# A change to a kernel

A Trainium2 kernel in raw Bass. Each change is traced through the code before it is run; then its result is given, and at the end why.

## The inputs

From the reference program:

~~~python
D_MODEL = 1024
BATCH = 1
SEQ = 1024
DEPTH = 1
DEC_BATCH = 8
DEC_SEQ = 4
PAST_LEN = 512
PAGE_SIZE = 128
HEAD_DIM = 64
MIX_W = D_MODEL
RW_W = MIX_W // 2
ATT_W = MIX_W - RW_W
RW_HEADS = RW_W // HEAD_DIM
ATT_HEADS = ATT_W // HEAD_DIM
IDX_HEADS = 4
IDX_DIM = 64
MAX_TOPK = 256
Q_BLOCK = 128
W_LORA = 64
A_LORA = 64
G_LORA = 128
GN_EPS = 64e-5
LN_EPS = 1e-5
D_FF = 11 * D_MODEL // 4
CONV_W = 3
NUM_BUCKETS = 32
MAX_DISTANCE = 128
DEEPNORM_ALPHA = (2 * DEPTH) ** 0.25
DEEPNORM_BETA = (8 * DEPTH) ** -0.25
SHIFT_COLS = 3 * RW_W + W_LORA + A_LORA + G_LORA
ATT_COLS = 3 * ATT_W + IDX_HEADS * IDX_DIM + IDX_DIM + IDX_HEADS
IN_COLS = SHIFT_COLS + ATT_COLS
kernel_name = 'rwkv7_dsa_hybrid_step'
~~~

The reference program's inputs, by name, type and shape:

~~~text
x_prompt: float32 [1, 1024, 1024]
x_sample: float32 [8, 4, 1024]
cache_k: float32 [1, 40, 128, 8, 64]
cache_v: float32 [1, 40, 128, 8, 64]
cache_kidx: float32 [1, 40, 128, 64]
page_table: int32 [8, 4]
state_wkv: float32 [1, 8, 8, 64, 64]
state_shift: float32 [1, 8, 1, 1792]
state_conv: float32 [1, 8, 2, 2816]
rel_bias: float32 [32, 8]
w_in: float32 [1, 1024, 3652]
shift_mu: float32 [1, 1792]
rw_w0: float32 [1, 512]
rw_w_up: float32 [1, 64, 512]
rw_a0: float32 [1, 512]
rw_a_up: float32 [1, 64, 512]
rw_g_up: float32 [1, 128, 512]
rw_k_k: float32 [1, 512]
rw_k_a: float32 [1, 512]
rw_r_k: float32 [1, 8, 64]
rw_gn_g: float32 [1, 512]
rw_gn_b: float32 [1, 512]
w_out: float32 [1, 1024, 1024]
ln1_g: float32 [1, 1024]
ln1_b: float32 [1, 1024]
ffn_w_up: float32 [1, 1024, 5632]
ffn_conv_w: float32 [1, 3, 2816]
ffn_conv_b: float32 [1, 2816]
ffn_w_down: float32 [1, 2816, 1024]
ln2_g: float32 [1, 1024]
ln2_b: float32 [1, 1024]
~~~

## The kernel

This version passes the check below. Parts that the changes do not touch are left out, as marked.

~~~python
import math
from contextlib import ExitStack
import numpy as np
import concourse.bass as bass
from concourse import mybir
F32 = mybir.dt.float32
F16 = mybir.dt.float16
I32 = mybir.dt.int32
U32 = mybir.dt.uint32
ALU = mybir.AluOpType
ACT = mybir.ActivationFunctionType
AX = mybir.AxisListType
P = 128
DM = 1024
# ... lines 15 to 18 left out
KT = DM // P
D = 64
H = 8
HP = H // 2
# ... lines 23 to 51 left out
G0 = CO0 + 1700
# ... lines 53 to 78 left out
FIRST_ITEM = {12: (("derive", 0),), 22: (("place", 0), ("lmix", 0)), 23: (("lmix", 1), ("lshift", 0)),
              24: (("lshift", 1), ("ltanh", 0), ("scale", 0, 0)), 25: (("ltanh", 1), ("scale", 0, 1), ("shift", 0, 0)),
              26: (("square", 0), ("scale", 0, 2), ("shift", 0, 1)), 27: (("ss", 0), ("ln", 0), ("shift", 0, 2)),
              28: (("norm", 0), ("gate", 0)), 29: (("scan", 0), ("exp", 0, 0), ("exp", 0, 1)), 30: (("km", 0), ("fin", 0, 0)),
              31: (("fin", 0, 1), ("fin", 0, 2))}
# ... lines 84 to 133 left out
        for h in range(IH):
            b.add(("index", j, k0, h), "act")
            if (n, h) == WI_STEP:
                b.add(("wi", 0), "act")
        if n in BIAS_STEPS:
            b.add(BIAS_STEPS[n], "act")
    for k in range(2):
        b.add(("sindex", k), "act")
    b.add(("row", SL_V, 0), "act")
    token_rows(SL_V, "act", 1, 0, lambda: [b.add(("sisum", k), "dve") for k in range(2)])
    token_rows(SL_V + 1, "act")
    for s in range(SL_Q, SL_RW + 6):
        cols(s)
    cols(SL_RW + 6, (0,))
    for kind, u in att_order():
        if kind == "col":
            b.add(("col", SL_RW + 6, 1, u), "act")
            b.last_of_slab[SL_RW + 6] = len(b.by) - 1
            continue
        if kind == "rw":
            rw_step_banks(b, *u)
            continue
        if kind[0] == "s":
            sample_banks(b, kind, u)
            continue
        j, hp = UNITS[u]
        if kind == "lg":
            for q in range(1 if j < 4 else 2):
                for h in (2 * hp, 2 * hp + 1):
                    b.add(("lg", j, h, q), "dve")
        if kind == "pt":
            for h in (2 * hp, 2 * hp + 1):
                for q in range(len(blocks4(j))):
                    b.add(("pt", j, h, q), pt_by(j, h, q))
        if kind == "av":
            b.add(("av", j, hp), "dve")
    rw_banks(b)
    late_banks(b, cols, token_rows)
    return b
def sample_banks(b, kind, g):
    if kind == "slogits":
        for k in (1, 0):
            b.add(("slg", g, k), "dve")
    if kind == "sprobs":
        for k in range(2):
            b.add(("spt", g, k), "act")
    if kind == "svalues":
        b.add(("sav", g), "act")
    if kind == "sheads":
        b.add(("sat", g), "act")
NI = 2 * HP
# ... lines 185 to 197 stand in the diff
             (3, "bo"): ("zout",), (2, "gh"): ("zvar",), (2, "exp", 0): ("zrstd",), (3, "lx", 3): ("zfo",), (3, "tl", 1): ("zmxl",)}
RW_DRAIN = (
    ("lp", "b", 3), ("ch", "c", 1), ("rstd", "d"), ("ch", "c", 2), ("lx", "b", 3), ("ch", "c", 3), ("lp", "b", 4), ("ch", "c", 4), ("zg", "d"),
    ("fo", "d", 0), ("fo", "d", 1), ("fo", "d", 2), ("ch", "c", 5), ("lx", "b", 4), ("ch", "c", 6), ("lp", "b", 5), ("mxl", "d"), ("y", "c"),
    ("ch", "c", 7), ("lx", "b", 5), ("cen", "c"), ("wz", "b"), ("var", "c"), ("gh", "b"), ("ry", "b"), ("ch", "b", 0), ("rstd", "c"),
    ("ch", "b", 1), ("split", "", 0), ("ch", "b", 2), ("ch", "b", 3), ("ch", "b", 4), ("ch", "b", 5), ("ch", "b", 6), ("fo", "c", 0), ("fo", "c", 1),
    ("y", "b"), ("split", "", 1), ("zg", "c"), ("fo", "c", 2), ("cen", "b"), ("mxl", "c"), ("ch", "b", 7), ("out", "b", 0), ("var", "b"),
    ("out", "b", 1), ("rstd", "b"), ("zg", "b"), ("out", "b", 2), ("out", "b", 3), ("out", "b", 4), ("fo", "b", 0), ("fo", "b", 1),
    ("fo", "b", 2), ("mxl", "b"))
def rw_order():
    steps = []
    for k in range(1, NI + 1):
        items = {"p": k, "a": k - 1, "b": k - 2, "c": k - 3, "d": k - 4}
        for kind, who, *x in RW_PERIOD:
            if who == "z0":
                if k == 1:
                    steps.append((kind, 0))
                continue
            first = k == 1 and who == "a" and kind in ("fin", "norm", "exp", "km")
            if not 0 <= items[who] < NI or first:
                continue
            steps.append((kind, items[who], *x))
            steps += [(name, 0) for name in RW_SAMPLE.get((k, kind, *x), ())]
    first = [n for n, step in enumerate(RW_PERIOD) if step == RW_DRAIN[0]][0]
    items = {"a": NI, "b": NI - 1, "c": NI - 2, "d": NI - 3}
    for kind, who, *x in RW_PERIOD[:first]:
        if who in ("b", "c", "d"):
            steps.append((kind, items[who], *x))
    for kind, who, *x in RW_DRAIN:
        steps.append((kind, *x) if kind == "split" else (kind, items[who], *x))
    return steps
RW_BANKS = {
    "gate": (("zw", "act"), ("za", "act")), "ss": (("ss", "dve"),), "bo": (("bo", "dve"),), "bv": (("bv", "act"),),
    "am": (("am", 0, "act"), ("am", 1, "act")), "wz": (("wz", 0, "act"), ("wz", 1, "act")),
    "gh": (("gr", 0, "dve"), ("gr", 1, "dve"), ("h", 0, "dve"), ("h", 1, "dve")),
    "ry": (("y0", 0, "act"), ("y0", 1, "act")),
    "y": (("y", "dve"),), "cen": (("cen", "act"),), "var": (("var", "act"),), "zg": (("zg", "dve"),),
    "zgate": (("zzw", "dve"), ("zza", "dve"), ("zzg", "act")), "zsquare": (("zss", "dve"),), "zbo": (("zbo", "dve"),),
    "ztl": (("ztl", "act"),), "zsm": (("zsm", "dve"), ("zam", "dve")), "za2": (("za2", "act"), ("zbv", "act")),
    "zx": (("zx", "dve"),), "zwt": (("zwt", 0, "act"), ("zwt", 1, "act"), ("zz", "act")),
    "zws": (("zws", 0, "dve"), ("zws", 1, "dve")), "zy": (("zys", "act"), ("zyu", 0, "dve"), ("zyu", 1, "dve")),
    "zload": tuple(("zload", c, "act") for c in range(HP)), "zout": tuple(("zout", c, "act") for c in range(HP)),
    "zst": tuple(("zst", c, "dve") for c in range(HP)), "zcen": (("zcen", "act"),), "zvar": (("zvar", "act"),)}
def rw_step_banks(b, kind, i, *x):
    for name, *y, by in RW_BANKS.get(kind, ()):
        b.add((name, i, *y), by)
    if kind == "ch":
        b.add(("ch", i, *x), "dve")
    if kind == "tl":
        b.add(("tl", i, *x), "act")
    if kind == "sm":
        for h in range(2):
            b.add(("sm", i, *x, h), "dve")
    if kind == "lp":
# ... lines 252 to 254 left out
    if kind == "lx":
# ... lines 256 to 357 left out
def rconstants():
# ... lines 359 to 361 left out
    before, upto = j < t, j <= t
# ... lines 363 to 367 left out
    c["cen"] = (np.eye(P) - (r[:, None] // D == r[None, :] // D) / D).astype(f)
# ... lines 369 to 380 left out
def step_kernel(nc, i, o):
    ctx = ExitStack()
    with ctx:
# ... lines 384 to 387 left out
        def words(at, *shape):
            n = int(np.prod(shape))
            a = arena[:, at:at + n]
            if len(shape) == 2:
                return a.rearrange("p (a b) -> p a b", b=shape[1])
            if len(shape) == 3:
                return a.rearrange("p (a b c) -> p a b c", b=shape[1], c=shape[2])
            if len(shape) == 4:
                return a.rearrange("p (a b c d) -> p a b c d", b=shape[1], c=shape[2], d=shape[3])
            return a
# ... lines 398 to 405 left out
        MXH = [halves(MX0 + q * half, KT // 2, TOK) for q in range(2)]
        MXL = [halves(MX0 + q * half + half // 2, KT // 2, TOK) for q in range(2)]
# ... lines 408 to 410 left out
        UP0 = G0 + TOK * HSPILL
        HB = [G0 + TOK * h_slot(f) for f in range(FT)]
# ... lines 413 to 422 left out
        TF = [words(G0 + 4 * TH2 * q, 4, TH2) for q in range(3)]
        cursor = [CO0]
        def const(*shape):
            at = cursor[0]
            cursor[0] += int(np.prod(shape))
            assert cursor[0] <= G0
# ... lines 429 to 439 left out
        MU, W0, A0, KKP, KAP, RKP, GNG, GNB = (
# ... lines 441 to 453 left out
        QT = words(G0, HP, TOK)
        KTT = words(G0 + HP * TOK, HP, TOK)
        VT = words(G0 + 2 * HP * TOK, TQ + 1, H * D)
        IX0 = G0 + 2 * HP * TOK + (TQ + 1) * H * D
# ... lines 458 to 469 left out
        XF = words(G0, KT, TOK)
        OHT = words(G0 + KT * TOK, 3 * P)
        OHS = words(G0 + KT * TOK + 3 * P, NT, LS)
        RBI = words(G0 + KT * TOK + 3 * P + NT * LS, NT, H * NT)
        RBW = words(G0 + KT * TOK + 3 * P + NT * LS + NT * H * NT, H, P)
        BST = words(IX0, H, 3 * P)
        assert H * 3 * P <= NIX and KT * TOK + 3 * P + NT * LS + NT * H * NT + H * P <= IX0 - G0
        KIP = words(G0 + HP * TOK, NB // 2, PAST)
        QIB = words(G0 + HP * TOK + NB // 2 * PAST, NB // 2, 2 * NT * IH)
        SRL = words(G0 + HP * TOK + NB // 2 * PAST + P, LS)
# ... lines 480 to 510 left out
        freed = {"act": sem("freed_by_act"), "dve": sem("freed_by_dve")}
# ... lines 512 to 546 left out
        def emptied(eng, name):
            n = plan.number(name)
            eng.wait_ge(freed[plan.by[n]], plan.nth[n])
# ... lines 550 to 554 left out
        wkv_out, wkvs_out, rconsts_in, rawl_in, raw_in, zr_in, s_in, lowrank_in, mx_ready = (sem(n) for n in (
            "wkv_out", "wkvs_out", "rconsts_in", "rawl_in", "raw_in", "zr_in", "s_in", "lowrank_in", "mx_ready"))
# ... lines 557 to 667 left out
            if kind == "sheads" and g == 1:
                dve.wait_ge(aos_hi, 1)
                dve.scalar_tensor_tensor(MXL[1][:, :, T:TOK], AOS, XS, MXH[1][:, :, T:TOK], ALU.mult,
                                         ALU.subtract).then_inc(aos_lo, 1)
        def sample_queries(dve, link):
            dve.wait_ge(slab_lo, SL_OUT)
            link(dve.memset(QBD, 0.0))
            for hp in range(HP):
                for s2 in range(2):
                    s, h = slice(D * s2, D * s2 + D), 2 * hp + s2
                    last = dve.tensor_copy(QBD[s, :, hp, NT * h:NT * h + NT],
                                           QT[s, hp, T:TOK].rearrange("p (b t) -> p b t", t=NT))
            last.then_inc(qbd_ready, 1)
        def page_numbers(sp, r):
            at = [PG * (4 * (r % 2) + q) + g for q in range(4) for g in range(PG)]
            return [sp.value_load(PTB[0:1, n:n + 1], min_val=0, max_val=NPOOL - 1) for n in at]
        def load_pages(sp, r, q, pages):
            for g in range(PG):
                page = pages[PG * q + g]
                dst, cache = (SKB[q][:, g], i["kcache"]) if r < 2 else (SVB[q][:, g], i["vcache"])
                src = cache[bass.ds(page, 1)]
                src = src.rearrange("a p h s -> (a p) h s") if r < 2 else src.rearrange("a p n -> (a p) n")
                sp.dma_start(dst, src).then_inc(pages_in[q], 16)
        cursor = [WR0]
        def region(*shape):
            at = cursor[0]
            cursor[0] += int(np.prod(shape))
            return words(at, *shape)
        KS, RS, THA, SG = (region(HT) for _ in range(4))
        assert cursor[0] == WR0 + SW
        LOR = region(2, UC)
        KRB = region(3, HT)
        ONES2 = region(P)
        DCC = region(HP, 2 * TQ)
        assert cursor[0] <= WR0 + 3 * SW
        RAWL = words(cursor[0], 2, UC + 1)
        LL, E2, TM, TM2, KK = (region(HT) for _ in range(5))
        assert 2 * (UC + 1) <= 5 * HT
        RAW = region(3, HT + 1)
        VS, BE, GA = (region(HT) for _ in range(3))
        EX = region(8, C + 1)
        assert cursor[0] <= CO0
        KM = words(XT0 + 7680, HT)
        RESET = arena[:, XT0 + 7680 + HT:XT0 + 7680 + HT + HT // 2].bitcast(mybir.dt.bfloat16)
        assert 7680 + HT + HT // 2 <= KT * TOK
        WAUP = words(MX0 + half - 2 * TOK // 2, H * D)
        X1E = 5
        cursor[0] = G0 + X1E * DM
        YS, SQ, YC, RSTD, FO, GS, HD, RT = (region(HT) for _ in range(8))
        NORM = [(YS, SQ, YC, RSTD, FO)] * (NI - 1) + [tuple(words(XT0 + HT * n, HT) for n in range(5))]
# ... lines 718 to 724 stand in the diff
        ZTL = region(2, 3, D)
        assert cursor[0] <= END, cursor[0] - END
        SETS = (XT0, SET1)
        SM = [words(a, 8, 4, C) for a in SETS]
        TL = [words(a + 2048, 4, 3, P) for a in SETS]
        AM = [words(a + 3584, 8, C) for a in SETS]
        AL = [[words(a + 4096 + 512 * n, 8, C) for n in range(2)] for a in SETS]
        WZ = [words(a + 4096, 8, P) for a in SETS]
        TI = [words(a + 5120, 4, 2, C) for a in SETS]
        XI = [words(a + 5632, 8, C) for a in SETS]
        PP = [words(a + 6144, 2, 4, C // 2) for a in SETS]
        KB = [words(a + 6656, 8, 2, D) for a in SETS]
        GS3, HD3 = (a.rearrange("p (n i) -> p n i", i=D) for a in (GS, HD))
        RT3 = RT.rearrange("p (k t) -> p k t", t=P)
        cursor[0] = G0
        ZX = region(12, NS)
        ZE1, ZSQ, ZBE, ZGA, ZBON, ZGG, ZY, ZYC, ZRS, ZFO = (region(HP, NS) for _ in range(10))
        ZKR = region(HP, 2, NS)
        ZSM = region(2, 4, NS)
        ZAMS, ZIN, ZA2, ZXI = (region(2, NS) for _ in range(4))
        ZKB = region(2, 2, D)
        ZWT = region(2, 2, NS)
        ZZ = region(2, D)
        assert cursor[0] <= G0 + X1E * DM - 2048
        XZ = words(G0 + X1E * DM - 2048, HP, NB // 2, P)
        ZUE, ZVE = (words(G0 + X1E * DM - 2048 + 1024 * k, 2, NB * D) for k in range(2))
        SZ = words(G0 + X1E * DM, HP, NB * D)
        cursor[0] = SET1
        ZR, ZP = (region(12, NS) for _ in range(2))
        ZA = region(8, NS)
        ZLL, ZE2, ZE3, ZN, ZKK, ZKM = (region(HP, NS) for _ in range(6))
        ZRES = arena[:, cursor[0]:cursor[0] + HP * NS // 2].bitcast(mybir.dt.bfloat16)
        assert cursor[0] + HP * NS // 2 <= SET1 + 7680
        def rcon(name, *shape):
            at, n = RCONST_AT[name]
            a = RC[:, at:at + n]
            return a.rearrange("p (a b) -> p a b", b=shape[1]) if len(shape) == 2 else a
        MSM, ML, EYE2 = rcon("msm"), rcon("ml", 5, C), rcon("eye2")
        CEN, ZMSK, ZAM, EYE32, BSEL = (rcon(n) for n in ("cen", "zmsk", "zam", "eye32", "bsel"))
        BOTH = (slice(0, D), slice(D, P))
        flat = lambda a: a.rearrange("p a b -> p (a b)")
        per_entry = lambda a: a.rearrange("p (b i) -> p b i", i=D)
        kr_pair = lambda i: KRB[:, 0:2 + i % 2:1 + i % 2, :]
        def changed(a, l):
            return a.rearrange("p (n x m) -> p n x m", x=2, m=1 << l)[:, :, 1, :]
        def sampled(a):
            return a[:, T:UC].rearrange("p (b x) -> p b x", x=NT + 1)[:, :, 1:]
        def rw_raw_dma(sp, i):
            c, g = divmod(i, 2)
            for n, t in enumerate((c, 4 + c, 8 + c)):
                if g == 0:
                    sp.dma_start(RAW[:, n, 1:HT + 1], prw[t, :, 0:HT]).then_inc(raw_in, 16)
                else:
                    sp.dma_start(RAW[:, n, :], prw[t, :, HT - 1:T]).then_inc(raw_in, 16)
        def rw_first_sync(sp):
            emptied(sp, ("sat", 1))
            sp.wait_ge(aos_lo, 1)
            sp.wait_ge(outs_done, 16 * outs[0])
            sp.wait_ge(v_out, 32)
            for n in range(2):
                sp.dma_start(RAWL[:, n, 1:T + 1], prw[12 + n, :, 0:T]).then_inc(rawl_in, 16)
                sp.dma_start(RAWL[:, n, T + 1:UC + 1].rearrange("p (b x) -> p b x", x=NT + 1)[:, :, 1:],
                             prw[12 + n, :, T:TOK].rearrange("p (b t) -> p b t", t=NT)).then_inc(rawl_in, 16)
            rw_raw_dma(sp, 0)
            sp.dma_start(WAUP[0:D, :], i["w_up"]).then_inc(lowrank_in, 16)
            sp.dma_start(WAUP[D:P, :], i["a_up"]).then_inc(lowrank_in, 16)
            at, n = RCONST_AT["ones2"]
            sp.dma_start(ONES2, i["rconsts"][:, at:at + n]).then_inc(ones2_in, 16)
            sp.wait_ge(shifted, 3)
            rw_raw_dma(sp, 1)
        def rw_sync(sp, load_slab):
            sp.wait_ge(heads_lo, len(UNITS))
            n = RCONST_AT["msm"][1]
            sp.dma_start(RC[:, 0:n], i["rconsts"][:, 0:n]).then_inc(masks_in, 16)
            sp.dma_start(ZR, prw[0:12, :, T:TOK].rearrange("t p n -> p t n")).then_inc(zr_in, 16)
            sp.dma_start(GUP, i["g_up"]).then_inc(gup_in, 16)
            sp.dma_start(RC[:, n:], i["rconsts"][:, n:]).then_inc(rconsts_in, 16)
            state = lambda a, c, k, h: a[c].rearrange("(b k h o) i j -> k h (o i) b j", b=NB // 2, k=2, h=2)[k, h]
            for c in range(HP):
                for k, h in ((k, h) for k in range(2) for h in range(2)):
                    sp.dma_start(XZ[BOTH[k], c, :, D * h:D * h + D], state(i["wkv"], c, k, h)).then_inc(s_in, 16)
            def resid_tile(t):
                sp.dma_start(X1[:, t, :], i["x"][P * t:P * t + P]).then_inc(resid_in, 16)
            for n in range(2, NI):
                sp.wait_ge(shifted, 3 * n)
                rw_raw_dma(sp, n)
                if n == 3:
                    emptied(sp, ("zout", 0, HP - 1))
                    for c in range(HP):
                        for k, h in ((k, h) for k in range(2) for h in range(2)):
                            sp.dma_start(state(o["wkv_s"], c, k, h), XZ[BOTH[k], c, :, D * h:D * h + D]).then_inc(wkvs_out, 16)
                if n == 4:
                    sp.wait_ge(wkvs_out, 16 * 4 * HP)
                    sp.wait_ge(z_done, 1)
                if 4 <= n < NI:
                    sp.wait_ge(filled, plan.number(("y0", n - 3, 1)) + 1)
                    resid_tile(n - 4)
                if n >= 5 and n % 2 == 1:
                    c = (n - 5) // 2
                    emptied(sp, ("ch", 2 * c + 1, 7))
                    sp.dma_start(o["wkv_p"][c], ST[:, 2 * TQ, :]).then_inc(wkv_out, 16)
            sp.wait_ge(p_done, NI)
            emptied(sp, ("bo", NI - 1))
            sp.wait_ge(filled, plan.number(("y0", NI - 2, 1)) + 1)
            load_slab(SL_OUT)
            emptied(sp, ("x", NI - 1, 1, 1))
            sp.wait_ge(filled, plan.number(("x", NI - 1, 3, 1)) + 1)
            load_slab(SL_OUT + 1)
            emptied(sp, ("x", NI - 1, 2, 1))
            for t in range(NI - 4, X1E):
                resid_tile(t)
            for c in range(2, HP):
                emptied(sp, ("ch", 2 * c + 1, 7))
                sp.dma_start(o["wkv_p"][c], ST[:, 2 * TQ, :]).then_inc(wkv_out, 16)
        def rw_tensor(pe, mm, out_halves):
            low = {"zw": (BOTH[0], 0, WAUP), "za": (BOTH[1], 0, WAUP), "zg": (slice(0, P), 1, GUP)}
            def low_rank(i, name):
                (s, q, up), c = low[name], i // 2
                b = open_bank(pe, (name, i))
                mm(b[:, :], up[s, P * c:P * c + P], LOR[s, q, HT * (i % 2):HT * (i % 2) + HT], True, True).then_inc(filled, 1)
            def gate(i):
                if i == 0:
                    pe.wait_ge(lowrank_in, 32)
                    pe.wait_ge(lor_ready, 2)
                low_rank(i, "zw")
                low_rank(i, "za")
            def channel_sums(name, i, lhs, rhs, n=HT):
                b = open_bank(pe, (name, i))
                mm(b[:, 0:n], lhs, rhs, True, True).then_inc(filled, 1)
            def ss(i):
                if i == 0:
                    pe.wait_ge(ones2_in, 16)
                pe.wait_ge(sq_ready, i + 1)
                channel_sums("ss", i, ONES2, TM)
            def bo(i):
                pe.wait_ge(rk_ready, i + 1)
                channel_sums("bo", i, ONES2, TM)
            def tl(i, blk):
                if blk == 0:
                    pe.wait_ge(p_done, i + 1)
                b = open_bank(pe, ("tl", i, blk))
                for n, a in enumerate((KRB[:, 0, :], VS, BE, GA)):
                    last = nc.tensor.transpose(b[:, P * n:P * n + P], a[:, P * blk:P * blk + P], IDN)
                last.then_inc(filled, 1)
            def score_products(i, bp):
                bs = [open_bank(pe, ("sm", i, bp, h)) for h in range(2)]
                for k in range(2):
                    for m in range(2):
                        t = slice(P * (2 * bp + k) + C * m, P * (2 * bp + k) + C * m + C)
                        for a, c0 in ((BE, 0), (GA, 2 * C)):
                            for h in range(2):
                                last = mm(bs[h][BOTH[m], 4 * C * k + c0:4 * C * k + c0 + 2 * C], a[BOTH[h], t],
                                          kr_pair(i)[BOTH[h], :, t], True, True)
                                if (k, m, c0) == (1, 1, 2 * C):
                                    last.then_inc(filled, 1)
            def am(i):
                bs = [open_bank(pe, ("am", i, h)) for h in range(2)]
                for k in range(4):
                    for m in range(2):
                        t = slice(P * k + C * m, P * k + C * m + C)
                        for h in range(2):
                            last = mm(bs[h][BOTH[m], C * k:C * k + C], KRB[BOTH[h], 0, t], BE[BOTH[h], t], True, True)
                            if (k, m) == (3, 1):
                                last.then_inc(filled, 1)
            units = [(k, h) for h in range(2) for k in range(4)]
            def bv(i):
# ... lines 891 to 893 left out
                emptied(pe, ("tl", i, 3))
# ... lines 895 to 900 left out
            def level_products(i, l):
# ... lines 902 to 908 left out
                else:
                    emptied(pe, ("am", i, 1))
# ... lines 911 to 936 left out
            def wz(i):
# ... lines 938 to 940 left out
                for q in range(2):
                    b = open_bank(pe, ("wz", i, q))
# ... lines 943 to 951 left out
            def gh(i):
                w, t = WZ[i % 2], TL[i % 2]
                emptied(pe, ("wz", i, 1))
# ... lines 955 to 988 left out
            def ch(i, n):
# ... lines 990 to 993 left out
                else:
                    emptied(pe, ("ch", i, n - 1) if n else ("ch", i - 1, 7))
                b = open_bank(pe, ("ch", i, n))
# ... lines 997 to 999 left out
            def y(i):
                emptied(pe, ("gr", i, 1))
                emptied(pe, ("ch", i, 6))
# ... lines 1003 to 1008 left out
            def cen(i):
                emptied(pe, ("y", i))
                channel_sums("cen", i, CEN, NORM[i][0])
            def var(i):
                emptied(pe, ("cen", i))
                channel_sums("var", i, ONES2, NORM[i][1])
            def zg(i):
                low_rank(i, "zg")
# ... lines 1017 to 1021 left out
            def zgate(_):
                pe.wait_ge(gup_in, 16)
                for name in ("zw", "za", "zg"):
# ... lines 1025 to 1152 left out
            steps = {"gate": gate, "ss": ss, "bo": bo, "tl": tl, "sm": score_products, "am": am, "bv": bv, "lp": level_products,
                     "lx": level_update, "wz": wz, "gh": gh, "ry": ry, "ch": ch, "y": y, "cen": cen, "var": var, "zg": zg, "out": out,
# ... lines 1155 to 1160 left out
        def rw_scalar(act, link, split):
# ... lines 1162 to 1173 left out
            def scale(i, n):
                c = i // 2
                dst, slot, tile = ((KS, 1, 4 + c), (RS, 0, c), (VS, 2, 8 + c))[n]
# ... lines 1177 to 1180 left out
                if n == 2 and i:
                    act.wait_ge(filled, plan.number(("tl", i - 1, 3)) + 1)
                act.activation(dst, RAW[:, slot, 1:HT + 1], ACT.Copy, scale=OMMU[:, tile:tile + 1]).then_inc(scaled, 1)
            def gate(i):
# ... lines 1185 to 1191 left out
            def square(i):
                act.wait_ge(shifted, 3 * i + 1)
                if i:
                    act.wait_ge(filled, plan.number(("bo", i - 1)) + 1)
# ... lines 1196 to 1203 left out
            def ln(i):
# ... lines 1205 to 1208 left out
            def tl(i, blk):
# ... lines 1210 to 1213 left out
                b = wait_job(act, ("tl", i, blk))
                act.activation(KB[i % 2][:, blk:8:4, 0, :], b[:, 0:P].rearrange("p (h i) -> p h i", h=2), ACT.Copy)
                act.activation(flat(TL[i % 2][:, blk, :, :]), b[:, P:512], ACT.Copy).then_inc(freed["act"], 1)
            def am(i):
                for h in range(2):
                    b = wait_job(act, ("am", i, h))
# ... lines 1220 to 1229 left out
            def wz(i):
                for q in range(2):
                    b = wait_job(act, ("wz", i, q))
# ... lines 1233 to 1239 left out
            def cen(i):
                if i:
                    emptied(act, ("zg", i - 1))
                b = wait_job(act, ("cen", i))
                act.activation(NORM[i][1], b[:, :], ACT.Square)
                act.activation(NORM[i][2], b[:, :], ACT.Copy).then_inc(freed["act"], 1)
            def var(i):
                b = wait_job(act, ("var", i))
                act.activation(NORM[i][3], b[:, :], ACT.Ln, bias=GNEPS, scale=1.0 / D).then_inc(freed["act"], 1)
            def rstd(i):
                emptied(act, ("var", i))
                act.activation(NORM[i][3], NORM[i][3], ACT.Exp, scale=-0.5).then_inc(rstd_ready, 1)
            def fo(i, n):
                if n < 2:
                    return
                emptied(act, ("zg", i))
                act.activation(MXH[0][:, i // 2, HT * (i % 2):HT * (i % 2) + HT], NORM[i][4], ACT.Copy, scale=XS).then_inc(fo_hi, 1)
# ... lines 1257 to 1314 left out
            steps = {"lmix": lmix, "ltanh": ltanh, "scale": scale, "gate": gate, "square": square, "exp": exp, "ln": ln, "norm": norm, "tl": tl, "am": am, "bv": bv,
                     "lp": level_products, "wz": wz, "ry": ry, "cen": cen, "var": var, "rstd": rstd, "fo": fo,
                     "zgate": zgate, "zexp": zexp, "zln": zln, "split": wsplit, "ztl": ztl, "za2": za2, "zwt": zwt,
                     "zy": zy, "zcen": zcen, "zvar": zvar, "zrstd": zrstd, "zfo": zfo, "zload": zload, "zout": zout}
            def step(kind, *at):
                if kind in steps:
                    steps[kind](*at)
            return step
        def rw_vector(dve, link):
            def derive(_):
                dve.tensor_scalar(OMMU, MU, -1.0, 1.0, ALU.mult, ALU.add)
                dve.tensor_scalar(W0H, W0, 0.5, None, ALU.mult)
                dve.tensor_scalar(A0H, A0, 0.5, None, ALU.mult)
                dve.tensor_scalar(KAPH, KAP, 0.5, None, ALU.mult)
                dve.tensor_scalar(OMKAH, KAP, -0.5, 1.0, ALU.mult, ALU.add)
                dve.memset(GNEPS, GN_EPS).then_inc(derived_ready, 1)
                link(dve.memset(RESET, 1.0))
                link(dve.memset(RESET[:, 0:HT:C], 0.0))
            def place(_):
                dve.wait_ge(rawl_in, 64)
                dve.memset(EX[:, :, 0:1], 1.0)
                for n in range(2):
                    dve.memset(RAWL[:, n, 0:1], 0.0)
                    last = dve.tensor_copy(RAWL[:, n, T + 1:UC + 1:NT + 1], SSH[:, 12 + n, :])
                last.then_inc(state_placed, 1)
            def lshift(n):
                r = RAWL[:, n, :]
                dve.wait_ge(state_placed, 1)
                dve.wait_ge(lor_scaled, n + 1)
                dve.scalar_tensor_tensor(LOR[:, n, :], r[:, 0:UC], MU[:, 12 + n:13 + n], LOR[:, n, :], ALU.mult,
                                         ALU.add).then_inc(lor_shifted, 1)
            def ltanh(n):
                if n == 1:
                    dve.wait_ge(lor_tanh, 1)
                    dve.tensor_scalar(LOR[:, 1, :], LOR[:, 1, :], 0.5, 0.5, ALU.mult, ALU.add).then_inc(lor_ready, 1)
            def shift(i, n):
                c = i // 2
                dst, slot, tile = ((KS, 1, 4 + c), (RS, 0, c), (VS, 2, 8 + c))[n]
                if n == 0 and i % 2 == 0:
                    link(dve.memset(RAW[:, :, 0:1], 0.0))
                dve.wait_ge(scaled, 3 * i + n + 1)
                dve.scalar_tensor_tensor(dst, RAW[:, slot, 0:HT], MU[:, tile:tile + 1], dst, ALU.mult, ALU.add).then_inc(shifted, 1)
            def ss(i):
                b = wait_job(dve, ("ss", i))
                dve.tensor_scalar(TM2, b[:, :], 1e-24, None, ALU.max).then_inc(freed["dve"], 1)
            def scan(i):
                dve.wait_ge(gates_ready, i + 1)
                dve.tensor_tensor_scan(LL, RESET, SG, 0.0, ALU.mult, ALU.add).then_inc(ll_ready, 1)
            def km(i):
                c = slice(i // 2, i // 2 + 1)
                emptied(dve, ("za", i))
                dve.wait_ge(shifted, 3 * i + 3)
                link(dve.tensor_scalar(KM, THA, KAPH[:, c], OMKAH[:, c], ALU.mult, ALU.add))
                link(dve.tensor_tensor(KM, KM, KS, ALU.mult))
# ... lines 1369 to 1375 stand in the diff
                v3 = lambda a: a.rearrange("p (n t) -> p n t", t=C)
                if n == 0:
                    dve.wait_ge(norm_ready, i + 1)
                    dve.wait_ge(exp_ready, i + 1)
                    if i:
                        dve.wait_ge(filled, plan.number(("am", i - 1, 1)) + 1)
                    dve.scalar_tensor_tensor(KK, KS, KKP[:, c:c + 1], TM2, ALU.mult, ALU.mult)
                    link(dve.tensor_tensor(GA, KM, E2, ALU.mult))
                if n == 1:
                    if i >= 2:
                        emptied(dve, ("gr", i - 2, 1))
                    dve.scalar_tensor_tensor(BE, THA, 1.0, KK, ALU.add, ALU.mult)
                    link(dve.tensor_tensor(v3(KRB[:, 1 + i % 2, :]), v3(RS), e1, ALU.mult))
                if n == 2:
                    dve.tensor_tensor(v3(KRB[:, 0, :]), v3(KK), e3, ALU.mult)
                    dve.tensor_copy(DCC[:, c, 8 * g:8 * g + 8], EX[:, :, C])
                    dve.scalar_tensor_tensor(BE, BE, 0.5, E2, ALU.mult, ALU.mult).then_inc(p_done, 1)
            def score_products(i, bp):
                if (i, bp) == (0, 0):
                    dve.wait_ge(masks_in, 16)
                for h in range(2):
                    b = wait_job(dve, ("sm", i, bp, h))
                    u = 4 * h + 2 * bp
                    dve.tensor_tensor(SM[i % 2][:, u:u + 2, :, :].rearrange("p u a b -> p u (a b)"),
                                      b.rearrange("p (u n) -> p u n", u=2), bc(MSM, 2), ALU.mult).then_inc(freed["dve"], 1)
            def xi(i):
                x = XI[i % 2]
                if i == 0:
                    dve.wait_ge(rconsts_in, 16)
                emptied(dve, ("sm", i, 1, 1))
                dve.tensor_tensor(x, bc(EYE2, 8), SM[i % 2][:, :, 0, :], ALU.add).then_inc(xi_ready, 1)
            def level_update(i, l):
                m = 1 << l
                if l == 1:
                    dve.wait_ge(xi_ready, i + 1)
                for e in range(2):
                    own = XI[i % 2][:, e:8:2, :].rearrange("p w (n x m) -> p w n x m", x=2, m=m)[:, :, :, 1, :]
                    b = wait_job(dve, ("x", i, l, e))
                    new = b[:, 0:4 * 32].rearrange("p (w n m) -> p w n m", w=4, m=m)
                    dve.tensor_tensor(own, own, new, ALU.subtract).then_inc(freed["dve"], 1)
            def gh(i):
                c, g = divmod(i, 2)
                r0 = KRB[:, 1 + i % 2, :].rearrange("p (k t) -> p k t", t=P)
                for m in range(2):
                    b = wait_job(dve, ("gr", i, m)).rearrange("p (k x) -> p k x", x=2 * C)
                    dve.tensor_tensor(GS3[:, m:8:2], b[:, :, C:2 * C], bc(EYE2, 4), ALU.add)
                    dve.tensor_tensor(RT3[:, :, C * m:C * m + C], b[:, :, 0:C], r0[:, :, C * m:C * m + C],
                                      ALU.add).then_inc(freed["dve"], 1)
                if i:
                    emptied(dve, ("ch", i - 1, 7))
                for m in range(2):
                    b = wait_job(dve, ("h", i, m))
                    dve.tensor_tensor(HD3[:, m:8:2], b[:, 0:256].rearrange("p (a b) -> p a b", b=D),
                                      bcl(DCC[:, c, 8 * g + m:8 * g + 8:2], D), ALU.mult).then_inc(freed["dve"], 1)
                if g == 0:
                    dve.memset(ST[:, 0, :], 0.0).then_inc(st0_ready, 1)
            def ch(i, n):
                c, g = divmod(i, 2)
                if n == 0:
                    emptied(dve, ("h", i, 1))
                if (g, n) == (1, 7) and c:
                    dve.wait_ge(wkv_out, 16 * c)
                b = wait_job(dve, ("ch", i, n))
                dve.scalar_tensor_tensor(ST[:, 8 * g + n + 1, :], b[:, 0:D], DCC[:, c, 8 * g + n:8 * g + n + 1], HD3[:, n, :], ALU.mult,
                                         ALU.add).then_inc(freed["dve"], 1)
            def y(i):
                emptied(dve, ("y0", i, 1))
                if i == 0:
                    emptied(dve, ("zout", 0, HP - 1))
                b = wait_job(dve, ("y", i))
                dve.tensor_tensor(NORM[i][0], b[:, :], Y0.rearrange("p a b c -> p (a b c)"), ALU.add).then_inc(freed["dve"], 1)
            def fo(i, n):
                c = slice(i // 2, i // 2 + 1)
                _, _, YC, RSTD, FO = NORM[i]
                if n == 0:
# ... lines 1451 to 1457 stand in the diff
            def mxl(i):
                t = slice(HT * (i % 2), HT * (i % 2) + HT)
                if i == 4:
                    dve.wait_ge(filled, plan.number(("za", NI - 1)) + 1)
                dve.wait_ge(fo_hi, i + 1)
                link(dve.scalar_tensor_tensor(MXL[0][:, i // 2, t], NORM[i][4], XS, MXH[0][:, i // 2, t], ALU.mult, ALU.subtract))
            wide = lambda a: bcl(a, NS)
            ZR4, ZP4 = (a.rearrange("p t (b x) -> p t b x", x=NT) for a in (ZR, ZP))
            RZ, KZ, VZ = ZX[:, 0:4], ZX[:, 4:8], ZX[:, 8:12]
            def zshift(_):
                link(dve.memset(ZRES, 1.0))
                link(dve.memset(ZRES[:, 0:HP * NS:NT], 0.0))
                dve.wait_ge(zr_in, 16)
                for k in range(1, NT):
                    dve.tensor_copy(ZP4[:, :, :, k], ZR4[:, :, :, k - 1])
                link(dve.tensor_copy(ZP4[:, :, :, 0], SSH[:, 0:12, :]))
                link(dve.tensor_tensor(ZP, ZP, ZR, ALU.subtract))
                link(dve.tensor_tensor(ZP, ZP, wide(MU[:, 0:12]), ALU.mult))
                link(dve.tensor_tensor(ZX, ZP, ZR, ALU.add))
            def zgate(_):
                b = wait_job(dve, ("zzw", 0))
                dve.tensor_tensor(ZA[:, 0:4], b[:, 0:P].rearrange("p (c t) -> p c t", t=NS), wide(W0), ALU.add).then_inc(freed["dve"], 1)
                b = wait_job(dve, ("zza", 0))
                dve.tensor_tensor(ZA[:, 4:8], b[:, 0:P].rearrange("p (c t) -> p c t", t=NS), wide(A0), ALU.add).then_inc(freed["dve"], 1)
            def zscan(_):
                dve.wait_ge(zg_ready, 1)
                link(dve.tensor_tensor_scan(flat(ZLL), ZRES, flat(ZA[:, 0:4]), 0.0, ALU.mult, ALU.add))
                dve.tensor_tensor(ZE3, ZLL, ZA[:, 0:4], ALU.subtract).then_inc(zll_ready, 1)
                link(dve.tensor_tensor(ZKK, KZ, wide(KKP), ALU.mult))
                dve.tensor_tensor(ZSQ, ZKK, ZKK, ALU.mult).then_inc(zsq_ready, 1)
            def zsquare(_):
                b = wait_job(dve, ("zss", 0))
                dve.tensor_scalar(flat(ZN), b[:, 0:P], 1e-24, None, ALU.max).then_inc(freed["dve"], 1)
            def zkm(_):
                link(dve.tensor_tensor(ZKM, ZA[:, 4:8], wide(KAP), ALU.mult))
                link(dve.tensor_tensor(ZKM, ZKM, wide(OMKA), ALU.add))
                dve.tensor_tensor(ZSQ, RZ, wide(RKP), ALU.mult)
                link(dve.tensor_tensor(ZKM, ZKM, KZ, ALU.mult))
                dve.tensor_tensor(ZSQ, ZSQ, ZKM, ALU.mult).then_inc(zrk_ready, 1)
            def zbo(_):
                b = wait_job(dve, ("zbo", 0))
                dve.tensor_tensor(ZBON, b[:, 0:P].rearrange("p (c t) -> p c t", t=NS), VZ, ALU.mult).then_inc(freed["dve"], 1)
            def zfin(_):
                dve.wait_ge(zexp_ready, 1)
                link(dve.tensor_tensor(ZKK, ZKK, ZN, ALU.mult))
                link(dve.tensor_tensor(ZBE, ZKK, ZA[:, 4:8], ALU.mult))
                dve.tensor_tensor(ZKR[:, :, 0, :], ZKK, ZE3, ALU.mult)
                dve.tensor_tensor(ZKR[:, :, 1, :], RZ, ZE1, ALU.mult)
                dve.tensor_tensor(ZBE, ZBE, ZE2, ALU.mult)
                dve.tensor_tensor(ZGA, ZKM, ZE2, ALU.mult).then_inc(zp_done, 1)
            def zsm(_):
# ... lines 1509 to 1544 left out
            def zfo(_):
                dve.wait_ge(zr_ready, 1)
                link(dve.tensor_tensor(ZFO, ZYC, ZRS, ALU.mult))
                link(dve.tensor_tensor(ZFO, ZFO, wide(GNG), ALU.mult))
# ... lines 1549 to 1555 left out
            steps = {"derive": derive, "place": place, "lshift": lshift, "ltanh": ltanh, "shift": shift, "ss": ss, "scan": scan, "km": km, "bon": bon, "fin": fin, "sm": score_products, "xi": xi,
                     "lx": level_update, "gh": gh, "ch": ch, "y": y, "fo": fo, "mxl": mxl, "zshift": zshift, "zgate": zgate,
                     "zscan": zscan, "zsquare": zsquare, "zkm": zkm, "zbo": zbo, "zfin": zfin, "zsm": zsm, "zx": zx, "zws": zws, "zy": zy, "zst": zst,
# ... lines 1559 to 1563 left out
        def rw_gpsimd(pool, split):
            def mask(i, l):
                pool.tensor_tensor(AL[i % 2][l % 2], AM[i % 2], bc(ML[:, l - 1, :], 8), ALU.mult).then_inc(al_ready[i % 2], 1)
            def am(i):
                if i == 0:
                    pool.wait_ge(rconsts_in, 16)
                emptied(pool, ("am", i, 1))
# ... lines 1571 to 1579 left out
            def wsplit(n):
                if n == 1:
                    emptied(pool, ("y", NI - 1))
# ... lines 1583 to 1588 left out
            steps = {"am": am, "lp": level_products, "split": wsplit, "zwt": zwt}
# ... lines 1590 to 1593 left out
        X1 = words(G0, TQ + 1, DM)
        LN1P = words(G0 + (TQ + 1) * DM, 2, DM)
        PARTO = words(G0 + (TQ + 3) * DM, 2, SLAB)
# ... lines 1597 to 1606 left out
        Y2 = words(XT0, TQ, DM)
        Y2S = words(UB0, DM)
        LN2P = words(UB0 + DM, 2, DM)
        PARTD = words(UB0 + 3 * DM, 2, SLAB)
        assert (TQ + 3) * DM + 2 * SLAB <= UB0 - G0 and 3 * DM + 2 * SLAB <= 4 * UPW
        assert UB0 + 4 * UPW + 2 * TOK + FT * 2 * (NB + 1) + 24 <= END and (HSPILL - 8) * TOK <= UB0 - UP0
        x1d = nc.dram_tensor("x1d", [TOK, DM], F32, kind="Internal").ap()
# ... lines 1614 to 1635 left out
        def late_sync(sp, load_slab):
            emptied(sp, ("ch", NI - 1, 7))
            sp.dma_start(X1[:, X1E:TQ, :], i["x"][P * X1E:T].rearrange("(t p) n -> p t n", p=P)).then_inc(resid_in, 16)
            sp.dma_start(X1[0:NS, TQ, :], i["x"][T:TOK]).then_inc(resid_in, 16)
            load_slab(SL_OUT + 2)
            sp.dma_start(LN1P.rearrange("p a b -> p (a b)"), i["ln1"].broadcast_to([P, 2 * DM])).then_inc(ln1_in, 16)
# ... lines 1642 to 1667 left out
            sp.dma_start(LN2P.rearrange("p a b -> p (a b)"), i["ln2"].broadcast_to([P, 2 * DM])).then_inc(ln2_in, 16)
# ... lines 1669 to 1676 left out
        def late_tensor(pe, mm, rows, cols, sample_part, sample_sum, token_rows, out_halves):
            pe.wait_ge(mx_ready, 1)
            mxl, mxh = (lambda k: MXL[k // 4][:, k % 4]), (lambda k: MXH[k // 4][:, k % 4])
            out_halves(SL_OUT, range(0, 4), range(OUT_EARLY))
            token_rows(SL_OUT, mxl, mxh, PARTO[:, 0, :], OUT_EARLY)
            rows(SL_OUT + 1, mxl, mxh, ts=(0,))
            token_rows(SL_OUT + 1, mxl, mxh, PARTO[:, 1, :])
            for kind, t in ln1_order():
                if kind == "part":
                    sample_part(SL_OUT + 2, mxl, mxh)
                    sample_part(SL_OUT + 3, mxl, mxh)
# ... lines 1688 to 1696 left out
                if kind == "row":
                    rows(SL_OUT + 2, mxl, mxh, ts=(t,))
                    rows(SL_OUT + 3, mxl, mxh, ts=(t,))
# ... lines 1700 to 1922 left out
        def layer_norm(dve, link, x, done, par):
            tn = x.shape[0]
            dve.bn_stats(LNS[0:tn, 0:6], x[:, 0:DM // 2])
            link(dve.bn_stats(LNS[0:tn, 6:12], x[:, DM // 2:DM]))
# ... lines 1927 to 1932 left out
        def late_vector(dve, link):
            dve.wait_ge(resid_in, 16 * X1E)
# ... lines 1935 to 1944 left out
            for n, first in ((0, OUT_EARLY), (1, 1)):
# ... lines 1946 to 1948 left out
                dve.wait_ge(resid_in, 16 * (X1E + 2))
# ... lines 1950 to 2123 left out
            dve.wait_ge(resid_in, 16 * (X1E + 4))
# ... lines 2125 to 2454 left out
            def link(ins):
                chain[0] += 1
                ins.then_inc(act_chain, 1)
                act.wait_ge(act_chain, chain[0])
# ... lines 2459 to 2586 left out
            def link(ins):
                chain[0] += 1
                ins.then_inc(dve_chain, 1)
                dve.wait_ge(dve_chain, chain[0])
# ... lines 2591 to 2817 left out
def lay_out(v):
    w = {k: np.asarray(a) for k, a in v.items()}
    x = np.concatenate([w["x_prompt"][0], w["x_sample"].reshape(NS, DM)])
# ... lines 2821 to 2869 left out
OUTS = {"kt": (P, HP, TOK), "kit": (D, TOK), "v": (TOK, H * D), "prw": (RWT, P, TOK), "wkv_p": (HP, P, D), "wkv_s": (HP, P, 8, D),
        "y": (TOK, DM), "conv": (P, FT, 2 * (NB + 1))}
def assemble(got):
# ... lines 2873 to 2877 left out
    out = (got["y"][None, :T], got["y"][T:].reshape(NB, NT, DM),
# ... lines 2879 to 2896 left out
~~~

## The check

Each version is built for the chip and then run in the instruction-level simulator with its race detector on. The run must end, and the outputs must be finite and agree with the reference within bounds. A version can fail by a data race, a semaphore race, a deadlock, NaN or inf, wrong values, a read of memory that it has not written, or a refusal by the build. The simulator fills memory that was never written with NaN and refuses most reads of bytes that still belong to an earlier tile.

## Change 1, to the kernel above

~~~diff
--- before.py
+++ after.py
@@ -185,13 +185,12 @@
 HT = T // 2
 RW_PERIOD = (
     ("exp", "a", 1), ("lp", "b", 3), ("norm", "a"), ("km", "a"), ("ch", "c", 1), ("rstd", "d"), ("lx", "b", 3), ("fin", "a", 0),
-    ("ch", "c", 2), ("lp", "b", 4), ("zg", "d"), ("bo", "a"), ("fin", "a", 1), ("fin", "a", 2),
-    ("fo", "d", 0), ("fo", "d", 1), ("fo", "d", 2), ("bon", "a"), ("scale", "p", 0), ("ch", "c", 3),
-    ("tl", "a", 0), ("tl", "a", 1), ("lx", "b", 4), ("shift", "p", 0), ("mxl", "d"), ("scale", "p", 1), ("ch", "c", 4), ("tl", "a", 2),
+    ("ch", "c", 2), ("lp", "b", 4), ("bo", "a"), ("fin", "a", 1), ("fin", "a", 2), ("bon", "a"), ("scale", "p", 0), ("ch", "c", 3),
+    ("tl", "a", 0), ("tl", "a", 1), ("lx", "b", 4), ("shift", "p", 0), ("scale", "p", 1), ("ch", "c", 4), ("tl", "a", 2),
     ("tl", "a", 3), ("lp", "b", 5), ("shift", "p", 1), ("sm", "a", 0), ("ch", "c", 5), ("zshift", "z0"), ("sm", "a", 1), ("lx", "b", 5),
-    ("am", "a"), ("scale", "p", 2), ("shift", "p", 2), ("gate", "p"), ("ch", "c", 6), ("wz", "b"), ("xi", "a"), ("square", "p"),
+    ("am", "a"), ("scale", "p", 2), ("shift", "p", 2), ("gate", "p"), ("ch", "c", 6), ("wz", "b"), ("xi", "a"), ("square", "p"), ("fo", "d", 0), ("fo", "d", 1), ("zg", "d"), ("fo", "d", 2),
     ("zgate", "z0"), ("bv", "a"), ("y", "c"), ("ch", "c", 7), ("lp", "a", 1), ("ss", "p"),
-    ("ln", "p"), ("cen", "c"), ("lx", "a", 1), ("zscan", "z0"), ("scan", "p"), ("gh", "b"), ("var", "c"),
+    ("ln", "p"), ("cen", "c"), ("lx", "a", 1), ("mxl", "d"), ("zscan", "z0"), ("scan", "p"), ("gh", "b"), ("var", "c"),
     ("lp", "a", 2), ("zsquare", "z0"), ("zln", "z0"), ("exp", "p", 0), ("ry", "b"), ("ch", "b", 0), ("lx", "a", 2), ("zkm", "z0"))
 RW_SAMPLE = {(2, "lp", 3): ("zexp", "zbo"), (2, "lx", 3): ("zfin",), (2, "bo"): ("ztl",), (2, "bon"): ("zsm",), (2, "fin", 2): ("zload",), (2, "tl", 1): ("za2",),
              (2, "tl", 3): ("zx",), (2, "sm", 1): ("zwt",), (2, "am"): ("zws",), (2, "xi"): ("zy",), (2, "bv"): ("zst",), (2, "lp", 1): ("zcen",),
@@ -718,7 +717,9 @@
         SET1 = cursor[0]
         cursor[0] += 7680
         ST = region(2 * TQ + 1, D)
-        BON = region(3, HT)
+        BON3 = region(3, HT)
+        fourth = [words(G0 + (X1E - 1) * DM, HT), KM]
+        BON = [BON3[:, i % 4, :] if i % 4 < 3 else fourth[i // 4] for i in range(NI)]
         Y0 = region(4, 2, C)
         RC = region(N_RCONST)
         GUP = region(H * D)
@@ -1369,7 +1370,9 @@
                 dve.scalar_tensor_tensor(TM, RS, RKP[:, c], KM, ALU.mult, ALU.mult).then_inc(rk_ready, 1)
             def bon(i):
                 b = wait_job(dve, ("bo", i))
-                dve.tensor_tensor(BON[:, i % 3, :], b[:, :], VS, ALU.mult).then_inc(freed["dve"], 1)
+                if i == 3:
+                    dve.wait_ge(wkvs_out, 16 * 4 * HP)
+                dve.tensor_tensor(BON[i], b[:, :], VS, ALU.mult).then_inc(freed["dve"], 1)
             def fin(i, n):
                 c, g = divmod(i, 2)
                 e1, e3 = EX[:, :, 1:C + 1], EX[:, :, 0:C]
@@ -1451,7 +1454,7 @@
                     dve.wait_ge(rstd_ready, i + 1)
                     link(dve.tensor_tensor(FO, YC, RSTD, ALU.mult))
                 if n == 1:
-                    link(dve.scalar_tensor_tensor(FO, FO, GNG[:, c], BON[:, i % 3, :], ALU.mult, ALU.add))
+                    link(dve.scalar_tensor_tensor(FO, FO, GNG[:, c], BON[i], ALU.mult, ALU.add))
                 if n == 2:
                     b = wait_job(dve, ("zg", i))
                     dve.scalar_tensor_tensor(FO, FO, GNB[:, c], b[:, :], ALU.add, ALU.mult).then_inc(freed["dve"], 1)
~~~

### Trace

1. The hunks, in the diff's order.
 - `RW_PERIOD`: `zg d` and `fo d 0,1,2` move from before `bon a` to after `square p`, now in the order `fo 0, fo 1, zg, fo 2`. `mxl d` moves to after `lx a 1`. This touches the PSUM job order, `freed["dve"]`, `rstd_ready` and `fo_hi`.
 - Allocation: `BON` of 3 slots becomes `BON3` plus `fourth = [words(G0 + (X1E - 1) * DM, HT), KM]`, selected per item.
 - `bon`: a new `dve.wait_ge(wkvs_out, 16 * 4 * HP)` at i == 3, and the destination is `BON[i]`.
 - `fo` n == 1: reads `BON[i]`.

2. Slots. NI = 8 and HT = 512. Items 0, 1, 2 take BON3 slots 0, 1, 2. Item 3 takes G0+4096..4608. Items 4, 5, 6 take slots 0, 1, 2, and item 7 takes `KM`. The list runs over `range(NI)`, and `fourth[i // 4]` gives 0 for item 3 and 1 for item 7. The comprehension's `i` does not rebind the input dictionary `i`. `KM` is assigned above this line. `BON3` reserves the same 1536 words, so every later region keeps its address. Each slice is [128, 512] fp32 in SBUF, legal as a VectorE output and input.

3. Are four slots needed, and enough? In period k, bon runs for item k-1 and fo for item k-4, with bon first. At k = 4, bon(3) precedes fo(0,1), so a ring of three would overwrite item 0. With the new list bon(3) goes to the spare words. bon(4) at k = 5 writes slot 0, after fo(0,1) at k = 4. At k = 8, bon(7) writes KM while item 4 in slot 0 is still to be read by fo(4,1). In the drain, fo(5), fo(6) and fo(7) read slot 1, slot 2 and KM. No live slot is overwritten by another bon.

4. Item 3's words. `XZ = words(G0 + X1E * DM - 2048, HP, NB // 2, P)` starts at G0+3072 with 4*4*128 = 2048 words, ending at G0+5120; its c = 2 part is exactly 4096..4608. `ZVE` starts at G0+4096 too. The last use of XZ is the DMA out, `sp.dma_start(state(o["wkv_s"], c, k, h), XZ[...]).then_inc(wkvs_out, 16)`: 4 c times 4 = 16 DMAs, total 256. The new wait is 16*4*4 = 256, the full sum, so no partial count can meet it. By the Trainium skill's DMA page the full increment means that the data has landed, hence the source has been read. The same DMAs follow `emptied(sp, ("zout", 0, HP - 1))`, so zout's ScalarE writes are ordered as well. ZUE and ZVE share bytes with XZ and must be finished when zout refills it.

5. Can that wait hang? SP reaches the DMAs after `sp.wait_ge(shifted, 9)`, whose last increment is shift(2,2) in period 2, and after zout, queued at (3, "bo"). VectorE reaches bon(3) in period 4. It even waits for `emptied(dve, ("zout", 0, HP - 1))` in y(0) at period 3. SP's n = 2 trip wants shifted 6. Nothing before the DMAs on SP needs bon(3) or a later VectorE step. No cycle.

6. Who next writes G0+4096..4608? `X1 = words(G0, TQ + 1, DM)` puts tile 4 there. The loop `4 <= n < NI` loads tiles 0..3, up to G0+4096 exactly. Tile 4 comes from `for t in range(NI - 4, X1E)` after `emptied(sp, ("x", NI - 1, 2, 1))`. That release is VectorE's lx(7,2) at the end of period 8. fo(3,1) is in period 7, earlier on VectorE. Its result is also waited for by `link`. Sample buffers from `ZX` on stay below G0+3072 by their assert. Closed.

7. KM as BON[7]. In period 8, VectorE writes KM in km(7), reads it for TM, and reads it in fin(7,0) under `link(dve.tensor_tensor(GA, KM, E2, ALU.mult))`. bon(7) follows fin(7,2), so the old value is dead and its last read is waited for. No km(8) exists: km runs for item k-1, k ends at NI, and the drain has no km. Each set ends at offset 7680 (`KB` at 6656 plus 1024), and KM starts at 7680; RESET starts after KM. NORM[7] takes XT0..2560. `Y2 = words(XT0, TQ, DM)` covers KM, but is a product of the late phase. `late_tensor` begins with `pe.wait_ge(mx_ready, 1)`; the lines that raise it, and the body of wsplit, are left out. The printed ones show no write to XT0+7680 before fo(7,1).

8. Does the `freed["dve"]` numbering still match? `emptied` counts by plan order, so VectorE must free in job order. `bo` is freed in bon; between them stand only fin 1 and 2, with no VectorE bank, and zload on ScalarE at k = 2. `zg` is freed in fo(d,2), the very next step. Neither pair is crossed by a VectorE release. At k = 2 the ztl between bo and bon is freed by ScalarE. Closed.

9. Deadlock through the moved group. fo(d,0) waits rstd_ready i+1, raised by rstd d early in the same period. PE's zg follows wz b, whose drains stand earlier on ScalarE. ScalarE's fo(d,2) waits `emptied(act, ("zg", i))`, then VectorE's mxl waits `fo_hi`, i+1, which that copy gives. Every wait points to a step earlier in the shared order, or to the same step on the engine upstream. cen(c) wants `emptied(act, ("zg", i - 1))`, item d: its fo 2 precedes cen. For d = 4 mxl also waits for za(7), filled by gate p at k = 7, before WAUP's words are overwritten in period 8. Fine.

10. NORM buffers shared by items 0..6. cen(c) writes SQ and YC only after zg(d) is emptied, hence after fo(d,0) read YC. var(c) writes RSTD behind PE's `emptied(pe, ("cen", i))`, also later. y(c) writes YS on VectorE after fo(d,0) met rstd d, which lies behind cen and var of item d. FO is rewritten by fo(d+1,0) only in the next period, after mxl(d) waited for the ScalarE copy and linked. FO's chain from fo 0 to fo 1 to fo 2 is linked. The Trainium skill's VectorE page warns that its DRAIN does not protect a same-engine read after write; the links here do.

11. Did removing the group take an ordering from others? ScalarE's fo(d,2) used to stall on VectorE work behind fin(a), just before `scale p 0` overwrites KS. Lines 1177 to 1180, where scale may wait, are partly left out. But in periods 2 and 3 item d is negative, so the passing order had no fo there and scale still had to be ordered against fin and bon. The same steps run in every period, so the order does not rest on fo. The jobs from bo to tl 3 are also the same as before, as zg stood before bo.

12. Drain. `RW_DRAIN[0]` is ("lp","b",3), found at index 1 as before. The drain gives item 5 its own rstd, zg, fo and mxl. Item 4 finishes within period 8. No step is doubled or lost, and the total count per period is unchanged.

13. Weighing. No fault was found in the printed lines. The riskiest access is bon(3)'s write over XZ; `dve.wait_ge(wkvs_out, 16 * 4 * HP)` closes it, and tile 4's wait closes its end of life. Second is KM's long life into the drain, resting partly on unseen late code. The forecast is that it passes.

Verdict before the run: it passes the check (chance of passing: 86 in 100).

### Result

The version passed the check. It also gave the right result on a Trainium2 chip.

## Why change 1 passed

A near version deadlocked:

~~~text
DeadlockException: Deadlock detected!
simulate(): machine quiescent with 53 timeline(s) still parked — deadlock:
  core 0 I-1213: parked on SemWait { wait: SyncWait { sync_type: semaphore, id: 121, ant_name: Some("freed_by_dve"), wait_mode: sem_ge_imm, wait_value: Some(425), wait_reg: None }, receive_overhead_ns: 0 }
  core 0 I-18716: parked on SemWait { wait: SyncWait { sync_type: semaphore, id: 121, ant_name: Some("freed_by_dve"), wait_mode: sem_ge_imm, wait_value: Some(425), wait_reg: None }, receive_overhead_ns: 8 }
[cut]
~~~

From that version to this one:

~~~diff
--- before.py
+++ after.py
@@ -719,5 +719,6 @@
         ST = region(2 * TQ + 1, D)
         BON3 = region(3, HT)
-        BON = [(BON3[:, 0, :], BON3[:, 1, :], BON3[:, 2, :], words(G0 + (X1E - 1) * DM, HT))[i % 4] for i in range(NI)]
+        fourth = [words(G0 + (X1E - 1) * DM, HT), KM]
+        BON = [BON3[:, i % 4, :] if i % 4 < 3 else fourth[i // 4] for i in range(NI)]
         Y0 = region(4, 2, C)
         RC = region(N_RCONST)
@@ -832,5 +833,4 @@
             load_slab(SL_OUT + 1)
             emptied(sp, ("x", NI - 1, 2, 1))
-            emptied(sp, ("zg", NI - 1))
             for t in range(NI - 4, X1E):
                 resid_tile(t)
~~~

The easiest break was the fourth bonus slot, whose words at `G0 + (X1E - 1) * DM` are also residual tile 4. Item 3 is safe there: `bon` waits for the full 256 of `wkvs_out`, and its read in `fo(3, 1)` comes in period 7. SP loads tile 4 only after `emptied(sp, ("x", NI - 1, 2, 1))`, in period 8.

Item 7 is read only in the drain, so `fourth[i // 4]` places it in `KM`, whose last use for item 7 is the linked product in `fin(7, 0)`. SP then needs no later wait.

The near version kept item 7 in tile 4's words and guarded them with `emptied(sp, ("zg", NI - 1))`. That closes a cycle. VectorE's `ch(7, 7)` waits `dve.wait_ge(wkv_out, 16 * c)`, which is 48. The third of those increments is SP's `wkv_p` store for c = 2, issued after the added wait. Bank `zg` of item 7 is released by `fo(7, 2)`, which follows `ch(7, 7)` in `RW_DRAIN`. The message shows timelines parked on `freed_by_dve` at 425; one of them is likely this SP wait, since the message names no pair. The rule is from the code: an engine must not wait for a release standing behind a wait that its own later DMA must satisfy.

The trace in hindsight. Steps 6 and 7 decided it: tile 4's load comes after item 3's read, and item 7's slot lies outside the X1 words. Step 8 is wrong in one detail: its "only" leaves out `zout`, which `RW_SAMPLE` puts between `bo` and `bon` at k = 3. ScalarE frees the `zout` banks, so its conclusion stands. The trace did not walk SP's tail against `dve.wait_ge(wkv_out, 16 * c)`, the chain that the near version broke; this change leaves it intact. Step 7 rested partly on left-out late lines and the body of `wsplit`, and step 11 on left-out waits in `scale`. The simulator pass settles those doubts for the check; the chip run shows only a right result there.

To carry over. When a buffer's life is extended into words that a later DMA fills, check both that the last read precedes the load and that any wait added for it does not hold back another DMA on that queue which the reader's engine needs first.
